# A change to a kernel

A Trainium2 kernel in Tile. Each change is traced through the code before it is run; then its result is given, and at the end why.

## The inputs

From the reference program:

~~~python
D_MODEL = 1024
BATCH = 1
SEQ = 512
DEPTH = 2
SSD_HEADS = 16
SSD_HEAD_DIM = 64
SSD_INNER = SSD_HEADS * SSD_HEAD_DIM
SSD_GROUPS = 2
SSD_STATE = 128
SSD_CONV = 4
SSD_CHUNK = 128
SSD_CONV_CH = SSD_INNER + 2 * SSD_GROUPS * SSD_STATE
SB_HEADS = 16
SB_HEAD_DIM = 64
SB_INNER = SB_HEADS * SB_HEAD_DIM
SB_BLOCK = 128
HY_SPLITS = [SSD_INNER, SSD_INNER + SSD_CONV_CH, SSD_INNER + SSD_CONV_CH + SSD_HEADS,
             SSD_INNER + SSD_CONV_CH + SSD_HEADS + SB_INNER,
             SSD_INNER + SSD_CONV_CH + SSD_HEADS + 2 * SB_INNER]
HY_IN_COLS = SSD_INNER + SSD_CONV_CH + SSD_HEADS + 3 * SB_INNER
HY_MIX = SSD_INNER + SB_INNER
ML_HEADS = 8
ML_QK_DIM = 64
ML_V_DIM = 128
ML_QK = ML_HEADS * ML_QK_DIM
ML_V = ML_HEADS * ML_V_DIM
ML_CHUNK = 128
ML_GATE_CAP = 15.0
ML_SPLITS = [ML_QK, 2 * ML_QK, 2 * ML_QK + ML_V, 2 * ML_QK + 2 * ML_V,
             2 * ML_QK + 2 * ML_V + ML_HEADS]
ML_IN_COLS = 2 * ML_QK + 2 * ML_V + 2 * ML_HEADS
D_FF = 2816
def setup_inputs(seed: int = 0) -> dict:
    key = jax.random.key(seed)
    ks = jax.random.split(key, 24)
    f32 = jnp.float32
    nrm = lambda kk, shape, s: jax.random.normal(kk, shape, f32) * s
    dt0 = jnp.exp(jax.random.uniform(ks[5], (N_EVEN, SSD_HEADS), f32, math.log(1e-3), math.log(1e-1)))
    return {
        "x": nrm(ks[0], (BATCH, SEQ, D_MODEL), 1.0),
        "norm_w": 1.0 + nrm(ks[1], (DEPTH, 2, D_MODEL), 0.02),
        "hy_in_w": nrm(ks[2], (N_EVEN, D_MODEL, HY_IN_COLS), D_MODEL ** -0.5),
        "ssd_conv_w": nrm(ks[3], (N_EVEN, SSD_CONV, SSD_CONV_CH), SSD_CONV ** -0.5),
        "ssd_conv_b": nrm(ks[4], (N_EVEN, SSD_CONV_CH), 0.02),
        "ssd_dt_bias": dt0 + jnp.log(-jnp.expm1(-dt0)),
        "ssd_a_log": jnp.log(jax.random.uniform(ks[6], (N_EVEN, SSD_HEADS), f32, 1.0, 16.0)),
        "ssd_d": 1.0 + nrm(ks[7], (N_EVEN, SSD_HEADS), 0.02),
        "ssd_norm_w": 1.0 + nrm(ks[8], (N_EVEN, SSD_INNER), 0.02),
        "sb_q_norm_w": 1.0 + nrm(ks[9], (N_EVEN, SB_HEAD_DIM), 0.02),
        "sb_k_norm_w": 1.0 + nrm(ks[10], (N_EVEN, SB_HEAD_DIM), 0.02),
        "hy_out_w": nrm(ks[11], (N_EVEN, HY_MIX, D_MODEL), HY_MIX ** -0.5),
        "ml_in_w": nrm(ks[12], (N_ODD, D_MODEL, ML_IN_COLS), D_MODEL ** -0.5),
        "ml_i_b": nrm(ks[13], (N_ODD, ML_HEADS), 0.01),
        "ml_f_b": jnp.linspace(3.0, 6.0, ML_HEADS, dtype=f32) + nrm(ks[14], (N_ODD, ML_HEADS), 0.02),
        "ml_norm_w": 1.0 + nrm(ks[15], (N_ODD, ML_V), 0.02),
        "ml_out_w": nrm(ks[16], (N_ODD, ML_V, D_MODEL), ML_V ** -0.5),
        "ffn_up_w": nrm(ks[17], (DEPTH, D_MODEL, 2 * D_FF), D_MODEL ** -0.5),
        "ffn_conv_w": nrm(ks[18], (DEPTH, FFN_CONV, 2 * D_FF), FFN_CONV ** -0.5),
        "ffn_conv_b": nrm(ks[19], (DEPTH, 2 * D_FF), 0.02),
        "ffn_down_w": nrm(ks[20], (DEPTH, D_FF, D_MODEL), D_FF ** -0.5),
    }
def setup_inputs(seed=0):
    import zlib
    import numpy as np
    out = dict(_drawn_inputs(seed))
    spreads = {}
    factors = {'ssd_conv_b': 2.804,
     'ssd_d': 6.142,
     'ssd_norm_w': 4.189,
     'sb_q_norm_w': 8.0,
     'sb_k_norm_w': 8.0,
     'ml_i_b': 8.0,
     'ml_norm_w': 7.594,
     'ffn_conv_b': 3.175}
    for name, (base, spread) in spreads.items():
        noise = np.random.default_rng([zlib.crc32(name.encode()), seed]).standard_normal(out[name].shape)
        drawn = base * np.exp(spread * noise) if base else spread * noise
        out[name] = __import__('jax').numpy.asarray(drawn.astype(out[name].dtype))
    for name, factor in factors.items():
        out[name] = (out[name] * factor).astype(out[name].dtype)
    return out
~~~

## The kernel

This version passes the check below. Parts that the changes do not touch are left out, as marked.

~~~python
import heapq
import math
import re
import numpy as np
import concourse.bass as bass
import concourse.tile as tile
from concourse import mybir
F32 = mybir.dt.float32
F32R = mybir.dt.float32r
AF = mybir.ActivationFunctionType
ALU = mybir.AluOpType
AX = mybir.AxisListType
PSUM = bass.MemoryType.PSUM
P = 128
T = 512
NB = 4
KD = 8
EPS = 1e-6
NEG = -1e30
FF = 22
DFF = 2816
def _feat(w):
    k, n = w.shape
    return list(w.reshape(k // P, P, n // P, P).transpose(2, 1, 0, 3))
def _tok(w):
    return list(w.reshape(4, 2, P, -1).transpose(0, 2, 1, 3))
# ... lines 27 to 61 left out
def _ffn_units(i, l):
    u = []
    up = _feat(i["ffn_up_w"][l])
    for j in range(FF):
        u += [up[j], up[FF + j]]
    dn = i["ffn_down_w"][l]
    parts = [_feat(dn[a:b]) for a, b in DOWN]
    for c in range(8):
        u += [p[c] for p in parts]
    return u
DOWN = [(0, 1024), (1024, 2048), (2048, 2816)]
X = lambda kind, *ns: [(kind, n) for n in ns]
# ... lines 74 to 88 left out
STEPS = {"ssd": 10, "att": 6, "kqv": 6}
L1_ORDER = [("k", 0), ("q", 0), ("k", 1), ("q", 1), ("v", 0), ("k", 2), ("q", 2), ("k", 3), ("q", 3), ("v", 1)] + [
    ("o", n) for n in range(8)]
def _consts():
    a = np.arange(P)
    ident = np.eye(P)
    tri = (a[:, None] <= a[None, :]).astype(float)
    ones = np.ones((P, P))
    mask_s = np.where(a[None, :] >= a[:, None], 0.0, NEG)
    mask_a = np.where(a[None, :] < a[:, None], 0.0, NEG)
    sel = np.zeros((P, 16))
    sel[a[:16], a[:16]] = 1.0
    sel[32 + a[:16], a[:16]] = 1.0
    scan = np.concatenate([np.zeros((P, 384)), (a[None, :] >= a[:, None]).astype(float)], axis=1)
    return np.concatenate([ident, tri, scan, ones, mask_s, sel, -sel], axis=1).astype(np.float32)
C_ID, C_TRI, C_SCAN, C_ONE, C_MS, C_SEL, C_NSEL, C_N = 0, 128, 256, 768, 896, 1024, 1040, 1056
def _params(i):
    cols, off = [], {}
    def add(name, a):
        off[name] = sum(c.shape[1] for c in cols)
        cols.append(a)
# ... lines 110 to 118 left out
    add("wq", col(np.tile(i["sb_q_norm_w"][0], 2)))
    add("wk", col(np.tile(i["sb_k_norm_w"][0], 2)))
# ... lines 121 to 128 left out
class View:
    def __init__(self, base, shape, chain=()):
        self.base, self.shape, self.chain = base, tuple(shape), chain
    def _then(self, shape, method, *args, **kw):
        return View(self.base, shape, self.chain + ((method, args, kw),))
    def __getitem__(self, idx):
        idx = idx if isinstance(idx, tuple) else (idx,)
        shape = []
        for i, d in enumerate(self.shape):
            if i >= len(idx):
                shape.append(d)
            elif isinstance(idx[i], slice):
                shape.append(len(range(*idx[i].indices(d))))
        return self._then(shape, "__getitem__", idx if len(idx) > 1 else idx[0])
    def rearrange(self, pattern, **sizes):
        side = lambda t: [x.strip("()").split() for x in re.findall(r"\([^)]*\)|\S+", t)]
        left, right = (side(t) for t in pattern.split("->"))
        known = dict(sizes)
        for names, d in zip(left, self.shape):
            have = math.prod(known[n] for n in names if n in known)
            for n in names:
                if n not in known:
                    known[n] = d // have
        return self._then([math.prod(known[n] for n in names) for names in right], "rearrange", pattern, **sizes)
    def bitcast(self, dt):
        return self._then(self.shape, "bitcast", dt)
    def unsqueeze(self, i):
        return self._then(self.shape[:i] + (1,) + self.shape[i:], "unsqueeze", i)
    def broadcast_to(self, shape):
        return self._then(shape, "broadcast_to", shape)
    def real(self):
        ap = self.base.real() if isinstance(self.base, VTile) else self.base
        for method, args, kw in self.chain:
            ap = getattr(ap, method)(*args, **kw)
        return ap
class VTile:
    def __init__(self, pool, shape, dt, tag, name, bufs):
        self.pool, self.shape, self.dt, self.tag, self.name, self.bufs = pool, shape, dt, tag, name, bufs
        self.psum = pool.space == PSUM
        self.made = None
    def real(self):
        if self.made is None:
            kw = {"tag": self.tag, "bufs": self.bufs} if self.tag else {}
            self.made = self.pool.real.tile(list(self.shape), self.dt, name=self.name, **kw)
        return self.made
class Pool:
    def __init__(self, real, bufs, space=None):
        self.real, self.bufs, self.space = real, bufs, space
    def tile(self, shape, dt, tag=None, name=None, bufs=None):
        t = VTile(self, tuple(shape), dt, tag, name, bufs or self.bufs)
        return View(t, shape)
# ... lines 180 to 182 left out
    def __init__(self, rec, name):
        self.rec, self.name = rec, name
    def __getattr__(self, method):
        return lambda *args, **kw: self.rec.add(self.name, method, args, kw)
LATENCY = {("scalar", "vector"): 131, ("vector", "scalar"): 128, ("vector", "vector"): 127, ("scalar", "scalar"): 140,
           ("scalar", "tensor"): 270, ("vector", "tensor"): 202, ("tensor", "scalar"): 197, ("tensor", "vector"): 197}
TABLES = {AF.Exp: 1, AF.Tanh: 1, AF.Sigmoid: 2, AF.Silu: 3}
class Recorder:
    def __init__(self):
        self.calls = []
        for e in ("tensor", "vector", "scalar", "gpsimd", "sync"):
            setattr(self, e, Engine(self, e))
    def add(self, engine, method, args, kw):
        c = Call()
        c.engine, c.method, c.args, c.kw, c.i = engine, method, args, kw, len(self.calls)
        views = [a for a in args if isinstance(a, View)] + [a for a in kw.values() if isinstance(a, View)]
        c.outs, c.ins = views[:1], views[1:]
        c.func = next((a for a in args if a in TABLES), None) if method == "activation" else None
        c.cost = self.cost(c)
        self.calls.append(c)
    @staticmethod
    def cost(c):
        out = c.outs[0]
        n = math.prod(out.shape[1:])
        psum = any(isinstance(v.base, VTile) and v.base.psum for v in c.ins)
        if c.engine == "tensor":
            m = c.ins[0].shape[-1]
            if c.method == "transpose":
                return max(109, 2.5 + n / 1.2)
            if c.ins[0].base.dt == F32R:
                return max(n / 2.4 + 2.5, m * 0.84)
            return max(4 * n / 2.4 + 5, 3.4 * m)
# ... lines 215 to 221 left out
        if c.engine == "scalar":
            ptr = sum(isinstance(c.kw.get(k), View) for k in ("bias", "scale"))
            return (52 if psum else 94) + 0.833 * n + 93.5 * ptr
        if c.engine == "sync":
            return math.prod(out.shape) * 4 / 360.0
        return 60 + 2.0 * n
    def order(self):
        calls = self.calls
        writer, readers, uses, first = {}, {}, {}, {}
        for c in calls:
            preds = {}
            for v in c.ins + c.outs:
                t = v.base
                if not isinstance(t, VTile):
                    continue
                first.setdefault(t, c)
                uses.setdefault(t, set()).add(c.i)
                if t in writer:
                    preds[writer[t]] = True
            ins = [v.base for v in c.ins if isinstance(v.base, VTile)]
            outs = [v.base for v in c.outs if isinstance(v.base, VTile)]
            for t in outs:
                for r in readers.get(t, ()):
                    preds.setdefault(r, False)
            for t in ins:
                readers.setdefault(t, []).append(c.i)
# ... lines 248 to 261 left out
        remaining = {t: len(u) for t, u in uses.items()}
        engines = ("tensor", "vector", "scalar", "gpsimd", "sync")
        free = dict.fromkeys(engines, 0.0)
        soon = {e: [] for e in engines}
        now = {e: [] for e in engines}
        table, done, result = None, {}, []
        def offer(c):
            for t in needs.get(c.i, ()):
                key = (t.pool, t.tag)
                f = freed.setdefault(key, [])
                k = turn[t] - t.bufs
                if k >= len(f):
                    waiting.setdefault((key, k), []).append(c)
                    return
                if k >= 0:
                    c.ready = max(c.ready, f[k] + 100)
            heapq.heappush(soon[c.engine], (c.ready, c.i))
# ... lines 279 to 281 left out
        while len(result) < len(calls):
# ... lines 283 to 296 left out
            if now[e]:
                i = now[e][0]
                if e == "scalar" and TABLES.get(calls[i].func, table) != table:
                    same = [j for j in now[e] if TABLES.get(calls[j].func, table) == table and j < i + SAME_TABLE]
                    i = min(same, default=i)
                now[e].remove(i)
                heapq.heapify(now[e])
# ... lines 304 to 316 left out
            for j in c.succs:
                d = calls[j]
                raw = d.preds[i]
                lag = LATENCY.get((e, d.engine), 150) if raw or e != d.engine else 0
                if e == d.engine == "tensor":
                    lag = 0
                d.ready = max(d.ready, end + lag)
                d.left -= 1
                if d.left == 0:
                    offer(d)
            for t in {v.base for v in c.ins + c.outs if isinstance(v.base, VTile) and v.base.tag}:
                remaining[t] -= 1
                if remaining[t] == 0:
# ... lines 330 to 336 left out
    def issue(self, nc):
        for i in self.order():
            c = self.calls[i]
            r = lambda a: a.real() if isinstance(a, View) else a
            getattr(getattr(nc, c.engine), c.method)(*(r(a) for a in c.args), **{k: r(v) for k, v in c.kw.items()})
SAME_TABLE = 60
W_BUFS = 5
RAW_BUFS = 2
SLOTS = 71
SLOT = 520
class Net:
    def __init__(self, tc, pools, xT, w, sizes, pp, off, cc, out, dbg=None):
# ... lines 349 to 358 left out
        c = self.const.tile([P, C_N], F32, name="cc")
        self.cc, self.cc_src = c, View(cc, cc.shape)
        self.pp = self.const.tile([P, pp.shape[1]], F32, name="pp")
        self.pp_src = View(pp, pp.shape)
        self.ccr = r = self.const.tile([P, 3 * P + 32], F32R, name="ccr")
        self.ident, self.tri, self.ones = c[:, 0:P], c[:, P : 2 * P], c[:, C_ONE : C_ONE + P]
        self.scan_mask = c[:, C_SCAN : C_SCAN + T]
        self.ident_r, self.ones_r, self.mask_s = r[:, 0:P], r[:, P : 2 * P], r[:, 2 * P : 3 * P]
        self.sel, self.nsel = r[:, 3 * P : 3 * P + 16], r[:, 3 * P + 16 : 3 * P + 32]
    def name(self, s):
        self.n += 1
        return f"{s}_{self.n}"
    def slot(self, s="s", dt=F32, n=T):
        return self.slots.tile([P, SLOT], dt, tag="slot", name=self.name(s))[:, 0:n]
    def sm(self, s="m", n=64, dt=F32, tag="sm", bufs=None):
        t = self.small.tile([P, 64], dt, tag=tag, name=self.name(s))
        return t[:, 0:n]
    def ps(self, tag="pj"):
        pool = "proj" if tag == "pj" else "work"
        return self.psp.tile([P, T], F32, tag=pool, name=self.name(tag))
    def param(self, name, n=0, w=1):
        o = self.off[name] + n
        return self.pp[:, o : o + w]
    def show(self, name, ap):
        if self.dbg is not None and name in self.dbg:
            d = self.dbg[name]
            self.nc.sync.dma_start(View(d, d.shape), ap)
    def prefetch(self, held=0):
        nc = self.nc
        while self.wi < len(self.sizes) and len(self.wq) + held < W_BUFS:
# ... lines 389 to 392 left out
            raw = self.wp.tile([P, 1024], F32, tag="raw", bufs=RAW_BUFS, name=self.name("raw"))[:, 0:n]
            nc.sync.dma_start(raw, src)
            if n == P:
                hl = self.wp.tile([P, KD, 32], F32R, tag="hl", bufs=1, name=self.name("hl"))
                rk = raw.rearrange("p (k c) -> p k c", k=KD)
                nc.scalar.copy(hl[:, :, 0:16], rk)
                nc.vector.tensor_tensor(hl[:, :, 16:32], rk, hl[:, :, 0:16].bitcast(F32), op=ALU.subtract)
                self.wq.append((hl, None))
                continue
            hi = self.wp.tile([P, 1024], F32R, tag="hi", bufs=W_BUFS, name=self.name("hi"))[:, 0:n]
            lo = self.wp.tile([P, 1024], F32R, tag="lo", bufs=W_BUFS, name=self.name("lo"))[:, 0:n]
            nc.scalar.copy(hi, raw)
            nc.vector.tensor_tensor(lo, raw, hi.bitcast(F32), op=ALU.subtract)
            self.wq.append((hi, lo))
    def unit(self, held=0):
        self.prefetch(held)
        u = self.wq.pop(0)
        self.prefetch(held + 1)
        return u
    def mm3(self, ps, a, b, start, stop):
        mm = self.nc.tensor.matmul
        mm(ps, a[0], b[0], start=start, stop=False)
        mm(ps, a[0], b[1], start=False, stop=False)
        mm(ps, a[1], b[0], start=False, stop=stop)
    def split(self, src, s="x", n=T):
        hi, lo = self.slot(s + "h", F32R, n), self.slot(s + "l", F32R, n)
        self.nc.scalar.copy(hi, src)
        self.nc.vector.tensor_tensor(lo, src, hi.bitcast(F32), op=ALU.subtract)
        return hi, lo
    def split_scaled(self, src, scale, s="x", n=T):
        hi, lo = self.slot(s + "h", F32R, n), self.slot(s + "l", F32R, n)
        self.nc.scalar.activation(hi, src, AF.Copy, scale=scale)
        self.nc.vector.scalar_tensor_tensor(lo, src, scale, hi.bitcast(F32), op0=ALU.mult, op1=ALU.subtract)
        return hi, lo
    def transpose(self, out, in_):
        k = in_.shape[0]
        self.nc.tensor.transpose(out, in_, self.ident[0:k, 0:k])
    def feat(self, ps, xs, u=None, start=True, stop=True):
        hi, lo = u or self.unit()
        k = hi.shape[-1] // P
        for j in range(k):
            c = slice(j * P, (j + 1) * P)
            self.mm3(ps, (hi[:, c], lo[:, c]), xs[j], start and j == 0, stop and j == k - 1)
    def tok_block(self, ps, xs, us, tb):
        t = slice(tb * P, (tb + 1) * P)
        n = us[0][0].shape[-1] // 2
        for k in range(KD):
            hi, lo = us[k // 2]
            c = slice((k % 2) * n, (k % 2 + 1) * n)
            self.mm3(ps[:, 0:n], (xs[k][0][:, t], xs[k][1][:, t]), (hi[:, c], lo[:, c]), k == 0, k == KD - 1)
    def rsqrt(self, y, x, n):
        v, I32 = self.nc.vector, mybir.dt.int32
        b, m = self.sm("nb", n), self.sm("nm", n)
        v.tensor_scalar(y.bitcast(I32), x.bitcast(I32), 1, None, op0=ALU.logical_shift_right)
        v.tensor_scalar(y.bitcast(I32), y.bitcast(I32), -1, 0x5F3759DF, op0=ALU.mult, op1=ALU.add)
        v.tensor_scalar(m, x, -0.5, None, op0=ALU.mult)
        for _ in range(3):
            v.tensor_tensor(b, y, y, op=ALU.mult)
            v.tensor_tensor(b, b, m, op=ALU.mult)
            v.scalar_tensor_tensor(y, b, 1.5, y, op0=ALU.add, op1=ALU.mult)
    def sumsq_add(self, acc, src, first):
        if first:
            self.nc.scalar.activation(acc, src, AF.Square)
            return
        sq = self.slot("sq")
        self.nc.scalar.activation(sq, src, AF.Square)
        self.nc.vector.tensor_tensor(acc, acc, sq, op=ALU.add)
    def rstd(self, acc, nfeat):
        nc = self.nc
        ps = self.ps("tt")
        parts = self.split(acc, "acc")
        for tb in range(NB):
            for j, p in enumerate(parts):
                nc.tensor.matmul(ps[:, 2 * tb : 2 * tb + 2], p[:, tb * P : (tb + 1) * P], self.ones_r[:, 0:2], start=j == 0, stop=j == 1)
        var, r = self.sm("var", 4, tag="keep"), self.sm("rstd", 4, tag="keep")
        nc.vector.tensor_scalar(var, ps[:, 0 : 2 * NB : 2], 1.0 / nfeat, EPS, op0=ALU.mult, op1=ALU.add)
        nc.gpsimd.tensor_tensor(r, var, self.mhalf[:, 0:NB], op=ALU.pow)
        dg = self.slot("dg")
        nc.vector.tensor_tensor(self.v3(dg, NB), self.ident.unsqueeze(1).broadcast_to([P, NB, P]),
                                r.unsqueeze(2).broadcast_to([P, NB, P]), op=ALU.mult)
        pb = self.ps("tt")
        for j, p in enumerate(self.split(dg, "dg")):
            nc.tensor.matmul(pb, self.ones_r, p, start=j == 0, stop=j == 1)
        rb = self.slot("rb")
        nc.scalar.copy(rb, pb)
        return var, r, rb
    def norm(self, h, wname):
        acc = self.slot("acc")
        xs = [self.split_scaled(h[k], self.param(wname, k), "xn") for k in range(KD)]
        for k in range(KD):
            self.sumsq_add(acc, h[k], k == 0)
        var, r, rb = self.rstd(acc, 1024)
        return xs, var, r, rb
    def log1pexp(self, dst, e, n):
        v = self.nc.vector
        t, s, q, a = (self.sm("l", n) for _ in range(4))
        v.tensor_scalar(t, e, 2.0, None, op0=ALU.add)
        v.reciprocal(t, t)
        v.tensor_tensor(s, e, t, op=ALU.mult)
        v.tensor_tensor(q, s, s, op=ALU.mult)
        v.tensor_scalar(a, q, 1.0 / 17, None, op0=ALU.mult)
        for k in (15, 13, 11, 9, 7, 5, 3):
            v.scalar_tensor_tensor(a, a, 1.0 / k, q, op0=ALU.add, op1=ALU.mult)
        v.scalar_tensor_tensor(a, a, 1.0, s, op0=ALU.add, op1=ALU.mult)
        v.tensor_scalar(dst, a, 2.0, None, op0=ALU.mult)
    def gate_proj(self, xs, rb):
        nc = self.nc
        hl, _ = self.unit()
        ps = self.ps()
        for k in range(KD):
            for j in range(2):
                nc.tensor.matmul(ps[0:32, :], hl[:, k, :], xs[k][j], start=(k == 0 and j == 0), stop=(k == KD - 1 and j == 1))
        g = self.slot("g")
        nc.vector.tensor_tensor(g[0:32, :], ps[0:32, :], rb[0:32, :], op=ALU.mult)
        pt = self.ps("tt")
        for tb in range(NB):
            self.transpose(pt[:, tb * 32 : tb * 32 + 32], g[0:32, tb * P : (tb + 1) * P])
        a = self.slot("ga")
        nc.scalar.copy(a[:, 0:P], pt[:, 0:P])
        a3 = a[:, 0:P].rearrange("p (b c) -> p b c", b=NB)
        r = self.sm("gp", 64)
        nc.vector.tensor_tensor(r.rearrange("p (b c) -> p b c", b=NB), a3[:, :, 0:16], a3[:, :, 16:32], op=ALU.add)
        return r
    def v3(self, ap, b):
        return ap.rearrange("p (b c) -> p b c", b=b)
    def ssd_gates(self, x):
        nc = self.nc
        e, ab, dt, da = self.sm("e"), self.sm("ab"), self.sm("dt", tag="keep"), self.sm("da", tag="keep")
        nc.vector.scalar_tensor_tensor(ab, x, -1.0, x, op0=ALU.mult, op1=ALU.max)
        nc.scalar.activation(e, ab, AF.Exp, scale=-1.0)
        self.log1pexp(dt, e, 64)
        nc.vector.scalar_tensor_tensor(dt, x, 0.0, dt, op0=ALU.max, op1=ALU.add)
        ea = self.sm("ea", 16)
        nc.scalar.activation(ea, self.param("rows", 16, 16), AF.Exp)
        nc.vector.scalar_tensor_tensor(self.v3(da, NB), self.v3(dt, NB), -1.0,
                                       ea.unsqueeze(1).broadcast_to([P, NB, 16]), op0=ALU.mult, op1=ALU.mult)
        ps = self.ps("tt")
        nc.tensor.matmul(ps[:, 0:64], self.tri, da, start=True, stop=True)
        nc.tensor.matmul(ps[:, 64:128], self.ones, da, start=True, stop=True)
        self.nacs, self.eacs, self.cd = (self.sm(s, tag="keep") for s in ("nacs", "eacs", "cd"))
        nc.vector.tensor_scalar(self.nacs, ps[:, 0:64], -1.0, None, op0=ALU.mult)
        nc.scalar.activation(self.eacs, ps[:, 0:64], AF.Exp)
        nc.scalar.activation(self.cd, ps[:, 64:128], AF.Exp)
        de = self.sm("de")
        nc.vector.tensor_tensor(de, ps[:, 64:128], self.nacs, op=ALU.add)
        nc.scalar.activation(de, de, AF.Exp)
        self.dt = dt
        self.dtd = self.sm("dtd", tag="keep")
        nc.vector.tensor_tensor(self.dtd, dt, de, op=ALU.mult)
        pf = self.ps("tt")
        for c in range(NB):
            nc.tensor.matmul(pf[0:16, c * P : (c + 1) * P], da[:, c * 16 : c * 16 + 16], self.tri, start=True, stop=True)
        self.acs = self.slot("acs", F32R)
        nc.gpsimd.memset(self.acs.bitcast(F32)[0:64, :], 0.0)
        nc.scalar.copy(self.acs[0:16, :], pf[0:16, :])
        nc.vector.tensor_tensor(self.acs[32:48, :], pf[0:16, :], self.acs[0:16, :].bitcast(F32), op=ALU.subtract)
    def xbc_tile(self, xs, rb, n):
        nc = self.nc
        ps = self.ps()
        self.feat(ps, xs)
        u, c = self.slot("u"), self.slot("c")
        nc.vector.tensor_tensor(u, ps, rb, op=ALU.mult)
        nc.scalar.activation(c, u, AF.Identity, scale=self.param("cw3", n), bias=self.param("cb", n))
        for d in (1, 2, 3):
            nc.vector.scalar_tensor_tensor(c[:, d:T], u[:, 0 : T - d], self.param(f"cw{3 - d}", n), c[:, d:T],
                                           op0=ALU.mult, op1=ALU.add)
        nc.scalar.activation(c, c, AF.Silu)
        return c
    def ssd_bc(self, b, c):
        nc = self.nc
        bs, cs = self.split(b, "b"), self.split(c, "c")
        pt = self.ps("tt")
        for k in range(3):
            self.transpose(pt[:, k * P : (k + 1) * P], b[:, k * P : (k + 1) * P])
        bt = self.split(pt[:, 0:384], "bt", 384)
        pc = self.ps("yy")
        for k in range(NB):
            s = slice(k * P, (k + 1) * P)
            self.mm3(pc[:, s], (bs[0][:, s], bs[1][:, s]), (cs[0][:, s], cs[1][:, s]), True, True)
        cb = self.slot("cb")
        nc.scalar.copy(cb, pc)
        return cs, bt, cb
    def ssd_quad(self, q, xs, cs, bt, cb):
        nc, v = self.nc, self.nc.vector
        def hs(ap, c0, n, h0, nh):
            return ap.rearrange("p (b c) -> p b c", b=NB)[:, c0 : c0 + n, h0 : h0 + nh].unsqueeze(3).broadcast_to([P, n, nh, 64])
        v4 = lambda ap, nh: ap.rearrange("p (b c d) -> p b c d", c=nh, d=64)
        h0 = 4 * q
        pick = lambda t, c: t[c // 2][:, (c % 2) * 256 : (c % 2) * 256 + 256]
        pick2 = lambda t, c: (pick([x[0] for x in t], c), pick([x[1] for x in t], c))
        xe, xd = [self.slot("xe"), self.slot("xe", n=256)], []
        for k in range(2):
            pt = self.ps("tt")
            for c in range(NB):
                self.transpose(pt[:, c * P : (c + 1) * P], xs[k][:, c * P : (c + 1) * P])
            b, h = self.slot("xd"), h0 + 2 * k
            for j, n in ((0, 2), (1, 1)):
                o = xe[j].rearrange("p (b c d) -> p b c d", c=4, d=64)[:, :, 2 * k : 2 * k + 2, :]
                v.tensor_tensor(o, v4(pt[:, j * 256 : j * 256 + n * P], 2), hs(self.dtd, 2 * j, n, h, 2), op=ALU.mult)
            v.tensor_tensor(v4(b, 2), v4(pt, 2), hs(self.dt, 0, 4, h, 2), op=ALU.mult)
            xd.append(b)
            yield
        xe = [self.split(xe[0], "xe"), self.split(xe[1], "xe", 256)]
        blk = lambda t, c: (t[0][:, c * P : (c + 1) * P], t[1][:, c * P : (c + 1) * P])
        ps = [self.ps("yy"), self.ps("yy")]
        for c in range(3):
            self.mm3(pick(ps, c), blk(bt, c), pick2(xe, c), True, True)
        st = [self.slot("st"), self.slot("st", n=256)]
        nc.scalar.copy(pick(st, 0), pick(ps, 0))
        for c in (1, 2):
            o = pick(st, c)
            v.tensor_tensor(v4(o, 4), v4(pick(st, c - 1), 4), hs(self.cd, c, 1, h0, 4), op=ALU.mult)
            v.tensor_tensor(o, pick(ps, c), o, op=ALU.add)
        ss = [self.split(st[0], "st"), self.split(st[1], "st", 256)]
        yield
        ps = [self.ps("yy"), self.ps("yy")]
        for c in range(3):
            self.mm3(pick(ps, c), blk(cs, c + 1), pick2(ss, c), True, True)
        yo = [self.slot("yo"), self.slot("yo", n=256)]
        for j, n in ((0, 2), (1, 1)):
            v.tensor_tensor(v4(yo[j], 4), v4(ps[j][:, 0 : n * 256], 4), hs(self.eacs, 2 * j + 1, n, h0, 4), op=ALU.mult)
        yield
        for k in range(2):
            x, d = xs[k], self.split(xd[k], "xd")
            y = self.slot("y")
            for e in range(2):
                h = h0 + 2 * k + e
                pe = self.ps("zz")
                nc.tensor.matmul(pe, self.sel[0:64, h : h + 1].broadcast_to([64, P]), self.acs[0:64, :], start=True, stop=False)
                nc.tensor.matmul(self.v3(pe, NB), self.ident_r, self.mask_s.unsqueeze(1).broadcast_to([P, NB, P]), start=False, stop=True)
                m = self.slot("E")
                for c in range(NB):
                    nc.scalar.activation(m[:, c * P : (c + 1) * P], pe[:, c * P : (c + 1) * P], AF.Exp,
                                         bias=self.nacs[:, c * 16 + h : c * 16 + h + 1])
                v.tensor_tensor(m, m, cb, op=ALU.mult)
                ms = self.split(m, "M")
                py = self.ps("yy")
                for c in range(NB):
                    f = slice(c * P + e * 64, c * P + e * 64 + 64)
                    self.mm3(py[0:64, c * P : (c + 1) * P], (d[0][:, f], d[1][:, f]), blk(ms, c), True, True)
                nc.scalar.copy(y[e * 64 : e * 64 + 64, :], py[0:64, :])
                yield
            pt = self.ps("tt")
            for c in range(3):
                self.transpose(pt[:, (c + 1) * P : (c + 2) * P], pick(yo, c)[:, k * P : (k + 1) * P])
            v.tensor_tensor(y[:, P:T], pt[:, P:T], y[:, P:T], op=ALU.add)
            v.scalar_tensor_tensor(x, x, self.param("D", 2 * q + k), y, op0=ALU.mult, op1=ALU.add)
            yield
    def z_tile(self, xs, rb, n, y, acc, first):
        nc = self.nc
        ps = self.ps()
        self.feat(ps, xs)
        z, s = self.slot("z"), self.slot("zs")
        nc.vector.tensor_tensor(z, ps, rb, op=ALU.mult)
        nc.scalar.activation(s, z, AF.Sigmoid)
        nc.vector.tensor_tensor(y, z, y, op=ALU.mult)
        nc.vector.tensor_tensor(y, y, s, op=ALU.mult)
        self.sumsq_add(acc, y, first)
    def kqv(self, xs, ev, r, pr, dt=None):
        nc, v = self.nc, self.nc.vector
        us = [self.unit(held=j) for j in range(4)]
        st = [self.slot("kqs"), self.slot("kqs")]
        vh, vl = self.slot("Vh", F32R), self.slot("Vl", F32R)
        raw = [self.slot("Vr"), self.slot("Vr")] if dt is not None else None
        for tb in range(NB):
# ... lines 658 to 662 left out
            if raw:
# ... lines 664 to 666 left out
                v.scalar_tensor_tensor(dt[:, tb * 16 : tb * 16 + 16], both[:, P : P + 16], rt, self.param("rows", 0, 16), op0=ALU.mult, op1=ALU.add)
            nc.scalar.activation(vh[:, b], src, AF.Copy, scale=rt)
            v.scalar_tensor_tensor(vl[:, b], src, rt, vh[:, b].bitcast(F32), op0=ALU.mult, op1=ALU.subtract)
            yield
        ss, f = self.sm("ss", 16), self.sm("f", 16)
        for j in range(2):
            sq = self.slot("sq")
            nc.scalar.activation(sq, st[j], AF.Square)
            v.tensor_reduce(ss[:, 8 * j : 8 * j + 8], self.v3(sq, 8), axis=AX.X, op=ALU.add)
        v.scalar_tensor_tensor(self.v3(ss, NB), self.v3(ss, NB), 1.0 / 64, ev.unsqueeze(2).broadcast_to([P, NB, 4]),
                               op0=ALU.mult, op1=ALU.add)
        self.rsqrt(f, ss, 16)
        for j in range(2):
            v.tensor_tensor(self.v3(st[j], 8), self.v3(st[j], 8), f[:, 8 * j : 8 * j + 8].unsqueeze(2).broadcast_to([P, 8, 64]), op=ALU.mult)
        yield
        pk, pq = self.ps("tt"), self.ps("tt")
# ... lines 683 to 687 left out
        for e in range(2):
# ... lines 689 to 691 left out
            nc.scalar.copy(kh[other], pk[own])
            v.tensor_tensor(kl[own], pk[own], kh[own].bitcast(F32), op=ALU.subtract)
            nc.scalar.activation(q[own], pq[own], AF.Copy, scale=self.wqk[own])
            v.scalar_tensor_tensor(q[other], pq[own], self.wqk[own], q[own].bitcast(F32), op0=ALU.mult, op1=ALU.subtract)
            K.append(kh)
            Q.append(q)
        self.kqv_of[pr] = (K, kl, Q, (vh, vl))
        yield
    def sb_pair(self, pr):
# ... lines 701 to 704 left out
        for e in range(2):
            rows = slice(e * 64, e * 64 + 64)
            py = self.ps("yy")
            for seg in ((0, 1), (2,), (3,)):
                pz = self.ps("zz")
                n, spans = 0, []
                for tb in seg:
# ... lines 712 to 714 left out
                    t = slice(tb * P, (tb + 1) * P)
                    nc.tensor.matmul(o, Q[e][:, t], K[e][:, 0:w], start=True, stop=False)
                    nc.tensor.matmul(o, Q[e][rows, t], kl[rows, 0:w], start=False, stop=True)
                    n += w
                gt, wt = self.slot("gt"), self.slot("wt")
                nc.scalar.activation(gt[:, 0:n], pz[:, 0:n], AF.Sigmoid, scale=-1.0)
                nc.scalar.activation(wt[:, 0:n], pz[:, 0:n], AF.Sigmoid)
                for tb, a, w in spans:
                    b = a + w
                    d = wt[:, b - P : b]
                    nc.gpsimd.affine_select(d, in_=d, compare_op=ALU.is_gt, fill=0.0, base=0, pattern=[[-1, P]], channel_multiplier=1)
                    rev, one = gt[:, a + 1 : b][:, ::-1], self.scan_mask[:, T - w + 1 : T][:, ::-1]
                    nc.vector.tensor_tensor_scan(rev, rev, one, 1.0, op0=ALU.mult, op1=ALU.max)
# ... lines 728 to 740 left out
    def ml_gates(self, xs, rb):
        nc, v = self.nc, self.nc.vector
        x = self.gate_proj(xs, rb)
        x3 = self.v3(x, NB)
        v.tensor_tensor(x3, x3, self.param("rows", 32, 16).unsqueeze(1).broadcast_to([P, NB, 16]), op=ALU.add)
        nc.scalar.activation(x, x, AF.Tanh, scale=1.0 / 15.0)
        v.tensor_scalar(x, x, 15.0, None, op0=ALU.mult)
        k3 = lambda t: t.rearrange("p (b c) -> p b c", b=NB)
        fc, ab, e, lf = (self.sm(s, 32) for s in ("fc", "ab", "e", "lf"))
        v.tensor_scalar(k3(fc), x3[:, :, 8:16], 0.0, None, op0=ALU.min)
        v.scalar_tensor_tensor(k3(ab), x3[:, :, 8:16], -1.0, x3[:, :, 8:16], op0=ALU.mult, op1=ALU.max)
        nc.scalar.activation(e, ab, AF.Exp, scale=-1.0)
        self.log1pexp(lf, e, 32)
        v.tensor_tensor(lf, fc, lf, op=ALU.subtract)
        ps = self.ps("tt")
        nc.tensor.matmul(ps[:, 0:32], self.tri, lf, start=True, stop=True)
        for c in range(NB):
            nc.tensor.matmul(ps[0:8, 32 + c : 33 + c], lf[:, c * 8 : c * 8 + 8], self.ones[:, 0:1], start=True, stop=True)
        b, g = self.sm("b", 32), self.sm("g", 4)
        v.tensor_copy(b, ps[:, 0:32])
        v.tensor_copy(g[0:8, :], ps[0:8, 32:36])
        d = self.sm("d", 32, tag="keep")
        v.tensor_tensor(k3(d), x3[:, :, 0:8], k3(b), op=ALU.subtract)
        pd = self.ps("tt")
        for c in range(NB):
            self.transpose(pd[0:8, c * P : (c + 1) * P], d[:, c * 8 : c * 8 + 8])
        M, mp = self.slot("M"), self.sm("mp", 8)
        dT = self.slot("dT")
        nc.scalar.copy(dT[0:8, :], pd[0:8, :])
        v.memset(mp[0:8, 0:1], 0.0)
        for c in range(NB):
            s = slice(c * P, (c + 1) * P)
            v.tensor_tensor_scan(M[0:8, s], dT[0:8, s], dT[0:8, s], mp[0:8, c : c + 1], op0=ALU.max, op1=ALU.max)
            v.tensor_copy(mp[0:8, 4 + c : 5 + c], M[0:8, c * P + P - 1 : c * P + P])
            if c < 3:
                v.tensor_tensor(mp[0:8, c + 1 : c + 2], g[0:8, c : c + 1], mp[0:8, 4 + c : 5 + c], op=ALU.add)
        self.mhl = self.slot("mhl", F32R)
        nc.gpsimd.memset(self.mhl.bitcast(F32)[0:64, :], 0.0)
        nc.scalar.copy(self.mhl[0:8, :], M[0:8, :])
        v.tensor_tensor(self.mhl[32:40, :], M[0:8, :], self.mhl[0:8, :].bitcast(F32), op=ALU.subtract)
        dg = self.sm("dg", 64)
        v.tensor_tensor(dg[0:8, :].rearrange("p (b c) -> p b c", b=8), self.ident[0:8, 0:8].unsqueeze(1).broadcast_to([8, 8, 8]),
                        mp[0:8, 0:8].unsqueeze(2).broadcast_to([8, 8, 8]), op=ALU.mult)
        pm = self.ps("tt")
        for c in range(NB):
            self.transpose(pm[:, c * 8 : c * 8 + 8], M[0:8, c * P : (c + 1) * P])
        nc.tensor.matmul(pm[:, 64:128], self.ones[0:8, :], dg[0:8, :], start=True, stop=True)
        mb = self.sm("mb", 64)
        v.tensor_copy(mb, pm[:, 64:128])
        self.wint, self.emt, self.eend, self.aold = (self.sm(s, 32, tag="keep") for s in ("wint", "emt", "eend", "aold"))
        v.tensor_tensor(self.wint, mb[:, 0:32], pm[:, 0:32], op=ALU.subtract)
        v.tensor_tensor(self.emt, b, pm[:, 0:32], op=ALU.add)
        v.tensor_tensor(self.eend, d, mb[:, 32:64], op=ALU.subtract)
        v.tensor_tensor(self.aold, mb[:, 0:32], mb[:, 32:64], op=ALU.subtract)
        for t, s in ((self.wint, 1.0), (self.emt, -1.0), (self.eend, 1.0), (self.aold, 1.0)):
            nc.scalar.activation(t, t, AF.Exp, scale=s)
        self.d = d
    def ml_k(self, xs, rb, n):
        ps = self.ps()
        self.feat(ps, xs)
        k = self.slot("k")
        self.nc.vector.tensor_tensor(k, ps, rb, op=ALU.mult)
        self.mk[n] = (k, self.split(k, "k"))
    def ml_q(self, xs, rb, n):
        ps = self.ps()
        self.feat(ps, xs)
        q = self.slot("q")
        self.nc.vector.scalar_tensor_tensor(q, ps, 0.125, rb, op0=ALU.mult, op1=ALU.mult)
        self.mq[n] = self.split(q, "q")
    def ml_v(self, xs, r, half):
        nc = self.nc
        us = [self.unit(held=j) for j in range(4)]
        self.mv[half] = []
        for tb in range(NB):
            ps = self.ps()
            self.tok_block(ps, xs, us, tb)
            hi, lo = self.slot("vh", F32R, SLOT), self.slot("vl", F32R, SLOT)
            h3, l3, p3 = self.v3(hi, 4), self.v3(lo, 4), self.v3(ps, 4)
            rt = r[:, tb : tb + 1]
            nc.gpsimd.memset(h3[:, :, 128:129].bitcast(F32), 1.0)
            nc.gpsimd.memset(h3[:, :, 129:130].bitcast(F32), 0.0)
            nc.gpsimd.memset(l3[:, :, 128:130].bitcast(F32), 0.0)
            nc.scalar.activation(h3[:, :, 0:128], p3, AF.Copy, scale=rt)
            nc.vector.scalar_tensor_tensor(l3[:, :, 0:128], p3, rt, h3[:, :, 0:128].bitcast(F32), op0=ALU.mult, op1=ALU.subtract)
            self.mv[half].append((h3, l3))
            yield
    def ml_core(self, half):
        nc, v = self.nc, self.nc.vector
        V = self.mv[half]
        hc = lambda ap, c, n=4: ap[:, c * 8 + half * 4 : c * 8 + half * 4 + n]
        sws = []
        for hh in range(4):
            h = half * 4 + hh
            pr, rows = h // 2, slice((h % 2) * 64, (h % 2) * 64 + 64)
            (_, kk), qq = self.mk[pr], self.mq[pr]
            pe = self.ps("zz")
            nc.tensor.matmul(pe, self.nsel[0:64, h : h + 1].broadcast_to([64, P]), self.mhl[0:64, :], start=True, stop=False)
            nc.tensor.matmul(self.v3(pe, NB), self.ident_r, self.mask_s.unsqueeze(1).broadcast_to([P, NB, P]), start=False, stop=True)
            E = self.slot("E")
            for c in range(NB):
                nc.scalar.activation(E[:, c * P : (c + 1) * P], pe[:, c * P : (c + 1) * P], AF.Exp,
                                     bias=self.d[:, c * 8 + h : c * 8 + h + 1])
            px = self.ps("yy")
            for c in range(NB):
                s = slice(c * P, (c + 1) * P)
                self.mm3(px[:, s], (kk[0][rows, s], kk[1][rows, s]), (qq[0][rows, s], qq[1][rows, s]), True, True)
            v.tensor_tensor(E, px, E, op=ALU.mult)
            sws.append(self.split(E, "sw"))
            yield
        kws = []
        for c in range(3):
            pt = self.ps("tt")
            for k in range(2):
                self.transpose(pt[:, k * P : (k + 1) * P], self.mk[half * 2 + k][0][:, c * P : (c + 1) * P])
            a = self.slot("kw", n=256)
            v.tensor_tensor(self.v3(a, 4), self.v3(pt[:, 0:256], 4), hc(self.eend, c).unsqueeze(2).broadcast_to([P, 4, 64]), op=ALU.mult)
            kws.append(self.split(a, "kw", 256))
        yield
        C, Cs = None, None
        outs = []
        for c in range(NB):
            s = slice(c * P, (c + 1) * P)
            num = self.slot("num", n=SLOT)
            n3 = self.v3(num, 4)
            for par in range(2):
                heads = (par, par + 2)
                pi = self.ps("yy")
                for j, hh in enumerate(heads):
                    self.mm3(pi[:, j * 130 : j * 130 + 130], (sws[hh][0][:, s], sws[hh][1][:, s]), (V[c][0][:, hh], V[c][1][:, hh]), True, True)
                nc.scalar.copy(n3[:, par::2, :], self.v3(pi[:, 0:260], 2))
                if c > 0:
                    po = self.ps("zz")
                    rows = slice(par * 64, par * 64 + 64)
                    for j, hh in enumerate(heads):
                        qq = self.mq[half * 2 + j]
                        self.mm3(po[:, j * 130 : j * 130 + 130], (qq[0][rows, s], qq[1][rows, s]),
                                 (Cs[0][rows, j * 130 : j * 130 + 130], Cs[1][rows, j * 130 : j * 130 + 130]), True, True)
                    for j, hh in enumerate(heads):
                        v.scalar_tensor_tensor(n3[:, hh, :], po[:, j * 130 : j * 130 + 130], hc(self.wint, c)[:, hh : hh + 1],
                                               n3[:, hh, :], op0=ALU.mult, op1=ALU.add)
            if c < 3:
                new = self.slot("C", n=260)
                for j in range(2):
                    pst = self.ps("yy")
                    vv = lambda x: x[:, 2 * j : 2 * j + 2, :].rearrange("p a b -> p (a b)")
                    kc = slice(j * P, (j + 1) * P)
                    self.mm3(pst[:, 0:260], (kws[c][0][:, kc], kws[c][1][:, kc]), (vv(V[c][0]), vv(V[c][1])), True, True)
                    for par in range(2):
                        rows = slice(par * 64, par * 64 + 64)
# ... lines 890 to 896 left out
                C = new
                Cs = self.split(C, "C", 260)
            r, ss, f = self.sm("r", 4), self.sm("ss", 4), self.sm("f", 4)
            v.scalar_tensor_tensor(r, n3[:, :, 128], -1.0, n3[:, :, 128], op0=ALU.mult, op1=ALU.max)
            v.tensor_tensor(r, r, hc(self.emt, c), op=ALU.max)
            v.reciprocal(r, r)
            sq = self.slot("sq")
            nc.scalar.activation(self.v3(sq, 4), n3[:, :, 0:128], AF.Square)
            v.tensor_reduce(ss, self.v3(sq, 4), axis=AX.X, op=ALU.add)
            v.tensor_tensor(ss, ss, r, op=ALU.mult)
            v.tensor_tensor(ss, ss, r, op=ALU.mult)
            v.tensor_scalar(ss, ss, 1.0 / 128, EPS, op0=ALU.mult, op1=ALU.add)
            nc.gpsimd.tensor_tensor(f, ss, self.mhalf[:, 0:4], op=ALU.pow)
            v.tensor_tensor(f, f, r, op=ALU.mult)
            hm = self.slot("hm")
            v.tensor_tensor(self.v3(hm, 4), n3[:, :, 0:128], f.unsqueeze(2).broadcast_to([P, 4, P]), op=ALU.mult)
            outs.append(hm)
            yield
        self.hm[half] = outs
    def ml_o(self, xs, rb, n):
        nc = self.nc
        ps = self.ps()
        self.feat(ps, xs)
        o = self.slot("o")
        nc.vector.tensor_tensor(o, ps, rb, op=ALU.mult)
        nc.scalar.activation(o, o, AF.Sigmoid)
        self.so[n] = o
    def ml_y(self, h):
        nc = self.nc
        half, hh = h // 4, h % 4
        pt = self.ps("tt")
        for c in range(NB):
            self.transpose(pt[:, c * P : (c + 1) * P], self.hm[half][c][:, hh * P : (hh + 1) * P])
        y = self.so[h]
        nc.vector.scalar_tensor_tensor(y, pt, self.param("mn", h), y, op0=ALU.mult, op1=ALU.mult)
        return self.split(y, "my")
    def ffn(self, l, h, last):
# ... lines 934 to 936 left out
        for j in range(FF):
            cc = []
            for part in range(2):
# ... lines 940 to 943 left out
                nc.vector.tensor_tensor(u, ps, rb, op=ALU.mult)
                nc.scalar.activation(c, u, AF.Identity, scale=self.param(f"fw{l}2", n), bias=self.param(f"fb{l}", n))
                for d in (1, 2):
                    nc.vector.scalar_tensor_tensor(c[:, d:T], u[:, 0 : T - d], self.param(f"fw{l}{2 - d}", n), c[:, d:T],
# ... lines 948 to 962 left out
    def load_x(self, a=0, b=KD):
        h = []
        for k in range(a, b):
            t = self.slot("h")
            self.nc.sync.dma_start(t, self.xT[k])
            h.append(t)
        return h
    def run(self):
        nc = self.nc
        self.mhalf = self.const.tile([P, 8], F32, name="mhalf")
# ... lines 973 to 980 left out
        self.wqk = self.const.tile([P, 1], F32, name="wqk")
        nc.vector.scalar_tensor_tensor(self.wqk, self.param("wq"), 0.125, self.param("wk"), op0=ALU.mult, op1=ALU.mult)
        xs, var, r, rb = self.norm(h, "nw00")
        del h
        ev = self.sm("ev", 4, tag="keep")
        nc.vector.tensor_scalar(ev, var, EPS, None, op0=ALU.mult)
        self.kqv_of, self.ysb = {}, {}
        xt, S = {}, {}
        def item(kind, n):
# ... lines 990 to 994 left out
            elif kind == "kqv":
                dt = self.sm("dtx") if n == 0 else None
                for k, _ in enumerate(self.kqv(xs, ev, r, n, dt)):
                    if n == 0 and k == NB - 1:
# ... lines 999 to 1021 left out
        def items(xs):
            for x in xs:
                yield from item(*x)
# ... lines 1025 to 1036 left out
        S.clear()
        self.ffn(0, h, False)
        for c in range(8):
            self.show(f"h2{c}", h[c])
# ... lines 1041 to 1060 left out
        for c in range(8):
# ... lines 1062 to 1064 left out
            self.show(f"h3{c}", h[c])
        self.ffn(1, h, True)
def drain(g):
    for _ in g:
        pass
def weave(a, na, b, nb):
    ia = ib = 0
    while a is not None or b is not None:
        if a is not None and (b is None or ia * nb <= ib * na):
            ia += 1
            if next(a, "end") == "end":
                a = None
        else:
            ib += 1
            if next(b, "end") == "end":
                b = None
def build(tc, xT, w, sizes, pp, off, cc, out, dbg=None):
    with tc.tile_pool(name="const", bufs=1) as const, tc.tile_pool(name="wp", bufs=1) as wp, \
            tc.tile_pool(name="slots", bufs=SLOTS) as slots, tc.tile_pool(name="small", bufs=12) as small, \
            tc.tile_pool(name="psp", bufs=4, space=PSUM) as psp:
        pools = Pool(const, 1), Pool(wp, 1), Pool(slots, SLOTS), Pool(small, 12), Pool(psp, 4, PSUM)
        net = Net(tc, pools, xT, w, sizes, pp, off, cc, out, dbg)
        net.run()
        with tc.manual_schedule():
            net.nc.issue(tc.nc)
        return net.nc
def prepare(inputs):
    i = {k: np.asarray(v) for k, v in inputs.items()}
    units = _units(i)
    sizes = [u.size // P for u in units]
    w = np.concatenate([u.reshape(-1) for u in units])
    pp, off = _params(i)
    xT = np.ascontiguousarray(i["x"][0].T).reshape(KD, P, T)
    return {"xT": xT, "w": w, "pp": pp, "cc": _consts()}, sizes, off
def kernel(**inputs):
    import concourse.bacc as bacc
    from concourse.bass_utils import run_bass_kernel_spmd
    arrays, sizes, off = prepare(inputs)
    nc = bacc.Bacc("TRN2", target_bir_lowering=False, num_devices=1)
    aps = {k: nc.dram_tensor(f"in_{k}", a.shape, F32, kind="ExternalInput").ap() for k, a in arrays.items()}
    out = nc.dram_tensor("out_h", (KD, P, T), F32, kind="ExternalOutput").ap()
    with tile.TileContext(nc) as tc:
        build(tc, aps["xT"], aps["w"], sizes, aps["pp"], off, aps["cc"], out)
    res = run_bass_kernel_spmd(nc, [{f"in_{k}": a for k, a in arrays.items()}], core_ids=[0])
    got = np.asarray(res.results[0]["out_h"])
    return np.ascontiguousarray(got.reshape(KD * P, T).T)[None]
~~~

## The check

Each version is built for the chip and then run in the instruction-level simulator with its race detector on. The run must end, and the outputs must be finite and agree with the reference within bounds. A version can fail by a data race, a semaphore race, a deadlock, NaN or inf, wrong values, a read of memory that it has not written, or a refusal by the build. The simulator fills memory that was never written with NaN and refuses most reads of bytes that still belong to an earlier tile. Tile gives a tile its slot at its first write; tiles of one tag take their slots in the order in which the code first writes them, while other ready work may be reordered; a deadlock over slots is found when the kernel is built.

## Change 1, to the kernel above

~~~diff
--- before.py
+++ after.py
@@ -515,6 +515,9 @@
         return r
     def v3(self, ap, b):
         return ap.rearrange("p (b c) -> p b c", b=b)
+    def keep_causal(self, a):
+        a3 = self.v3(a, NB)
+        self.nc.gpsimd.affine_select(a3, in_=a3, compare_op=ALU.is_ge, fill=0.0, base=0, pattern=[[0, NB], [1, P]], channel_multiplier=-1)
     def ssd_gates(self, x):
         nc = self.nc
         e, ab, dt, da = self.sm("e"), self.sm("ab"), self.sm("dt", tag="keep"), self.sm("da", tag="keep")
@@ -529,12 +532,12 @@
         ps = self.ps("tt")
         nc.tensor.matmul(ps[:, 0:64], self.tri, da, start=True, stop=True)
         nc.tensor.matmul(ps[:, 64:128], self.ones, da, start=True, stop=True)
-        self.nacs, self.eacs, self.cd = (self.sm(s, tag="keep") for s in ("nacs", "eacs", "cd"))
-        nc.vector.tensor_scalar(self.nacs, ps[:, 0:64], -1.0, None, op0=ALU.mult)
+        self.pacs, self.eacs, self.cd = (self.sm(s, tag="keep") for s in ("pacs", "eacs", "cd"))
+        nc.vector.tensor_copy(self.pacs, ps[:, 0:64])
         nc.scalar.activation(self.eacs, ps[:, 0:64], AF.Exp)
         nc.scalar.activation(self.cd, ps[:, 64:128], AF.Exp)
         de = self.sm("de")
-        nc.vector.tensor_tensor(de, ps[:, 64:128], self.nacs, op=ALU.add)
+        nc.vector.tensor_tensor(de, ps[:, 64:128], self.pacs, op=ALU.subtract)
         nc.scalar.activation(de, de, AF.Exp)
         self.dt = dt
         self.dtd = self.sm("dtd", tag="keep")
@@ -571,6 +574,7 @@
             self.mm3(pc[:, s], (bs[0][:, s], bs[1][:, s]), (cs[0][:, s], cs[1][:, s]), True, True)
         cb = self.slot("cb")
         nc.scalar.copy(cb, pc)
+        self.keep_causal(cb)
         return cs, bt, cb
     def ssd_quad(self, q, xs, cs, bt, cb):
         nc, v = self.nc, self.nc.vector
@@ -618,12 +622,12 @@
             for e in range(2):
                 h = h0 + 2 * k + e
                 pe = self.ps("zz")
-                nc.tensor.matmul(pe, self.sel[0:64, h : h + 1].broadcast_to([64, P]), self.acs[0:64, :], start=True, stop=False)
-                nc.tensor.matmul(self.v3(pe, NB), self.ident_r, self.mask_s.unsqueeze(1).broadcast_to([P, NB, P]), start=False, stop=True)
+                nc.tensor.matmul(pe, self.sel[0:64, h : h + 1].broadcast_to([64, P]), self.acs[0:64, :], start=True, stop=True)
                 m = self.slot("E")
                 for c in range(NB):
-                    nc.scalar.activation(m[:, c * P : (c + 1) * P], pe[:, c * P : (c + 1) * P], AF.Exp,
-                                         bias=self.nacs[:, c * 16 + h : c * 16 + h + 1])
+                    nc.scalar.activation(m[:, c * P : (c + 1) * P], pe[:, c * P : (c + 1) * P], AF.Relu, scale=-1.0,
+                                         bias=self.pacs[:, c * 16 + h : c * 16 + h + 1])
+                nc.scalar.activation(m, m, AF.Exp, scale=-1.0)
                 v.tensor_tensor(m, m, cb, op=ALU.mult)
                 ms = self.split(m, "M")
                 py = self.ps("yy")
@@ -794,7 +798,8 @@
         v.tensor_tensor(self.aold, mb[:, 0:32], mb[:, 32:64], op=ALU.subtract)
         for t, s in ((self.wint, 1.0), (self.emt, -1.0), (self.eend, 1.0), (self.aold, 1.0)):
             nc.scalar.activation(t, t, AF.Exp, scale=s)
-        self.d = d
+        self.nd = self.sm("nd", 32, tag="keep")
+        v.tensor_scalar(self.nd, d, -1.0, None, op0=ALU.mult)
     def ml_k(self, xs, rb, n):
         ps = self.ps()
         self.feat(ps, xs)
@@ -834,12 +839,13 @@
             pr, rows = h // 2, slice((h % 2) * 64, (h % 2) * 64 + 64)
             (_, kk), qq = self.mk[pr], self.mq[pr]
             pe = self.ps("zz")
-            nc.tensor.matmul(pe, self.nsel[0:64, h : h + 1].broadcast_to([64, P]), self.mhl[0:64, :], start=True, stop=False)
-            nc.tensor.matmul(self.v3(pe, NB), self.ident_r, self.mask_s.unsqueeze(1).broadcast_to([P, NB, P]), start=False, stop=True)
+            nc.tensor.matmul(pe, self.nsel[0:64, h : h + 1].broadcast_to([64, P]), self.mhl[0:64, :], start=True, stop=True)
             E = self.slot("E")
             for c in range(NB):
-                nc.scalar.activation(E[:, c * P : (c + 1) * P], pe[:, c * P : (c + 1) * P], AF.Exp,
-                                     bias=self.d[:, c * 8 + h : c * 8 + h + 1])
+                nc.scalar.activation(E[:, c * P : (c + 1) * P], pe[:, c * P : (c + 1) * P], AF.Relu, scale=-1.0,
+                                     bias=self.nd[:, c * 8 + h : c * 8 + h + 1])
+            nc.scalar.activation(E, E, AF.Exp, scale=-1.0)
+            self.keep_causal(E)
             px = self.ps("yy")
             for c in range(NB):
                 s = slice(c * P, (c + 1) * P)
~~~

### Trace

1. The diff, hunk by hunk.
 - (a) A new method `keep_causal(a)` views a [128,512] SBUF slot as [128,4,128] and issues one in-place `gpsimd.affine_select`.
 - (b) `ssd_gates` replaces `nacs` (negated cumulative sum) by `pacs` (the sum itself), tag "keep", and changes `de` from an add to a subtract.
 - (c) `ssd_bc` masks `cb` after its copy out of PSUM.
 - (d) `ssd_quad` drops the mask matmul on `pe`, splits Exp into a biased Relu per chunk and one whole-slot Exp.
 - (e) `ml_gates` replaces `self.d = d` by a new "keep" tile `self.nd`, equal to −d.
 - (f) `ml_core` makes the same substitution as (d), then masks `E`.
 No PSUM tag, slot count or semaphore is added by hand.

2. `keep_causal` geometry. The affine value at partition p, block b, column c is 0 + (−1)·p + 0·b + 1·c, so `is_ge` keeps c − p ≥ 0 and fills 0 elsewhere. At p=0 every column stays; at p=64 columns 64..127 of each of 4 blocks stay; at p=127 only column 127 stays. The old mask was `np.where(a[None, :] >= a[:, None], 0.0, NEG)`: column ≥ row is allowed. The two triangles agree, diagonal included.

3. Is the operand legal on GpSimd? Both callers pass a `self.slot(...)` tile, which is SBUF; the rule that GpSimd cannot touch PSUM is therefore not met. The instruction already exists in `sb_pair` with a 2-D tile and pattern `[[-1, P]]`; here the pattern has two entries, [0,4] and [1,128], matching the two free dims of shape (128,4,128). The Trainium skill does not say whether a zero step is allowed in this pattern; it is only an affine coefficient and the access pattern of the data itself stays dense. Small residual doubt.

4. Does the recorder see the select as a write and a read? `add` gathers positional views, then keyword views: `outs = views[:1]` is `a3`, `ins` is `in_`. Both resolve to the same base VTile, so the scalar copy before and the vector multiplies after become predecessors and successors. Part of `order` is left out, but the printed lines register writers for each view in `c.ins + c.outs`, and Tile derives its own cross-engine dependencies. The [P,4,128] shape gives cost 60 + 2·512, a scheduling figure only.

5. Do the eight Q7 cores need an extra wait? The Trainium skill's GPSIMD engine page warns that consecutive Pool instructions are not a barrier when a core reads partitions that another core wrote. The select works in place, so core k reads and writes only 16k..16k+15. Its input comes from ScalarE (`nc.scalar.copy(cb, pc)` or the Exp), a cross-engine edge that Tile semaphores cover. The neighbouring Pool calls, such as the `memset` of `mhl` and the `pow` on small tiles, touch other tiles.

6. `pacs`. `nc.vector.tensor_copy(self.pacs, ps[:, 0:64])` writes all 64 columns. `de` formerly was total + (−acs); now it is `ps[:, 64:128]` minus `pacs`, with one PSUM operand and one SBUF operand, which VectorE permits. Same value. The printed readers of `nacs` were `de` and the bias in `ssd_quad`; both are renamed. The left-out lines of `run`/`item` could name it, but nothing printed suggests so.

7. SSD exponent. `pe[s,t]` is acs_t for every partition, since `sel` picks row h and row 32+h of `acs`. The old result was exp(acs_t − acs_s). The new one is Relu(−acs_t + acs_s), then exp of its negative. Is acs_s − acs_t nonnegative wherever it matters? `da` is dt times −exp(a_log) with dt a softplus, so acs falls with t, and for t ≥ s the difference is ≥ 0 up to rounding. Relu leaves it, and the Exp recovers the old value. For t < s the difference is negative, Relu gives 0 and Exp gives 1: finite, no overflow. On the diagonal about 0 gives about 1.

8. Who zeroes the upper half in SSD, now that m is 1 there? `v.tensor_tensor(m, m, cb, op=ALU.mult)` with `cb` masked. Orientation: `mm3(pc[:, s], bs, cs)` has B stationary, so partitions are s and columns t, the same as `pe`. One masked `cb` per group serves all its heads; `ssd_bc` returns it after the select. The products are exact zeros at t < s.

9. Bias index first, middle, last: `c * 16 + h` runs from 0 (c=0,h=0) through 2·16+7=39 to 3·16+15=63, within 64 columns. The layout of `pacs` is that of `nacs`.

10. PSUM flags in (d) and (f). The only matmul now carries `start=True, stop=True` and writes all 512 columns of a full bank on 128 partitions, so the Relu reads written data. Removing the second matmul removes no wait that others need: the Relu now depends on the one writer.

11. mLSTM exponent. `nsel` gives pe = −M_t. The old result was exp(d_s − M_t). The new one is Relu(M_t − d_s), with bias `nd` = −d_s and scale −1. The scan uses max on both ops, `tensor_tensor_scan(M, dT, dT, mp[c], max, max)`, so M_t ≥ d_s for every s ≤ t in the chunk. Relu is again the identity on the causal part, up to the rounding of the split M. For t < s the value may be anything ≥ 0; Exp yields (0,1], which `keep_causal(E)` zeroes before `E` is multiplied by `px`. `px` is K-stationary, partitions s, columns t: the triangle is right.

12. `nd` as a tile. `v.tensor_scalar(self.nd, d, -1.0, ...)` writes all 32 columns; reads use `c * 8 + h`, 0 to 31. It is written before `ml_core`, whose order follows `ml_gates`, as `self.d` did.

13. Could one more "keep" tile exhaust 12 buffers? Layer 0 tiles (var, rstd, ev, dt, da, pacs, eacs, cd, dtd) plus norms precede it. In layer 1 the printed set is var, rstd, d, wint, emt, eend, aold, nd: eight. Buffers taken by a later tile are those of layer 0 tiles whose readers come earlier in the code. Moreover `d` now ends at `nd` rather than inside `ml_core`. No circular wait appears. Space is unchanged because the tag already owns its 12 buffers.

14. ScalarE details. Relu from PSUM with a [128,1] bias and immediate scale is an ordinary activation, and the Trainium skill's ScalarE page lists Relu as present in every table set. `TABLES` lacks Relu, so `c.func` is None and the table choice is unaffected. The whole-slot Exp in place follows four slice writes on the same tile, ordered by Tile.

15. Weighing. No fault is found. The riskiest new access is the two-dimensional in-place select on `cb` and `E`, closed by `pattern=[[0, NB], [1, P]], channel_multiplier=-1` matching the mask triangle. The clamp is closed by the sign of `da` and by the running maximum. Forecast: the version should pass, with remaining doubt about builder rules on the select and left-out readers of the renamed fields.

Verdict before the run: it passes the check (chance of passing: 90 in 100).

### Result

The version passed the check.

## Why change 1 passed

A near version produced NaN or inf:

~~~text
NonfiniteError: dt.float32@zz_200_916_set+384:[[512, 128], [1, 128]]_acted has 1 nonfinite elements, 0.006103515625%
~~~

From that version to this one:

~~~diff
--- before.py
+++ after.py
@@ -533,10 +533,10 @@
         nc.tensor.matmul(ps[:, 0:64], self.tri, da, start=True, stop=True)
         nc.tensor.matmul(ps[:, 64:128], self.ones, da, start=True, stop=True)
-        self.nacs, self.eacs, self.cd = (self.sm(s, tag="keep") for s in ("nacs", "eacs", "cd"))
-        nc.vector.tensor_scalar(self.nacs, ps[:, 0:64], -1.0, None, op0=ALU.mult)
+        self.pacs, self.eacs, self.cd = (self.sm(s, tag="keep") for s in ("pacs", "eacs", "cd"))
+        nc.vector.tensor_copy(self.pacs, ps[:, 0:64])
         nc.scalar.activation(self.eacs, ps[:, 0:64], AF.Exp)
         nc.scalar.activation(self.cd, ps[:, 64:128], AF.Exp)
         de = self.sm("de")
-        nc.vector.tensor_tensor(de, ps[:, 64:128], self.nacs, op=ALU.add)
+        nc.vector.tensor_tensor(de, ps[:, 64:128], self.pacs, op=ALU.subtract)
         nc.scalar.activation(de, de, AF.Exp)
         self.dt = dt
@@ -626,7 +626,8 @@
                 m = self.slot("E")
                 for c in range(NB):
-                    nc.scalar.activation(m[:, c * P : (c + 1) * P], pe[:, c * P : (c + 1) * P], AF.Exp,
-                                         bias=self.nacs[:, c * 16 + h : c * 16 + h + 1])
-                v.scalar_tensor_tensor(m, m, 3e38, cb, op0=ALU.min, op1=ALU.mult)
+                    nc.scalar.activation(m[:, c * P : (c + 1) * P], pe[:, c * P : (c + 1) * P], AF.Relu, scale=-1.0,
+                                         bias=self.pacs[:, c * 16 + h : c * 16 + h + 1])
+                nc.scalar.activation(m, m, AF.Exp, scale=-1.0)
+                v.tensor_tensor(m, m, cb, op=ALU.mult)
                 ms = self.split(m, "M")
                 py = self.ps("yy")
@@ -798,5 +799,6 @@
         for t, s in ((self.wint, 1.0), (self.emt, -1.0), (self.eend, 1.0), (self.aold, 1.0)):
             nc.scalar.activation(t, t, AF.Exp, scale=s)
-        self.d = d
+        self.nd = self.sm("nd", 32, tag="keep")
+        v.tensor_scalar(self.nd, d, -1.0, None, op0=ALU.mult)
     def ml_k(self, xs, rb, n):
         ps = self.ps()
@@ -841,6 +843,7 @@
             E = self.slot("E")
             for c in range(NB):
-                nc.scalar.activation(E[:, c * P : (c + 1) * P], pe[:, c * P : (c + 1) * P], AF.Exp,
-                                     bias=self.d[:, c * 8 + h : c * 8 + h + 1])
+                nc.scalar.activation(E[:, c * P : (c + 1) * P], pe[:, c * P : (c + 1) * P], AF.Relu, scale=-1.0,
+                                     bias=self.nd[:, c * 8 + h : c * 8 + h + 1])
+            nc.scalar.activation(E, E, AF.Exp, scale=-1.0)
             self.keep_causal(E)
             px = self.ps("yy")
~~~

With the additive mask gone, the exponent at t < s is no longer pushed to −1e30. There acs_t − acs_s is positive: `da` is dt times `-1.0` times `ea`, so acs falls along a chunk, and an unmasked Exp can exceed fp32 range. Masking afterwards comes too late, because the Exp itself has already written the value.

The line that keeps it right is `AF.Relu, scale=-1.0` with bias `self.pacs`. It forms max(acs_s − acs_t, 0), and the following `nc.scalar.activation(m, m, AF.Exp, scale=-1.0)` therefore stays between 0 and 1. On the causal side the clamp changes nothing beyond rounding. The masked `cb` then turns the ones at t < s into zeros.

The near version applied Exp straight to `pe` with bias `nacs` and clamped later with `3e38`, `op0=ALU.min`. Its message names a `zz` PSUM tile at +384, [128,128], "_acted": the activation of the last chunk, c = 3, had one nonfinite element. The clamp on `m` came after the activation that the check refused. The `zz` tag also serves other tiles, so the SSD site is likely rather than named. The rule, that an activation result must be finite, comes from the message.

On a chip. No chip run of this version is shown, and a pass in the simulator leaves that open.

The trace in hindsight. The forecast was right. Steps 7 and 8 decided it: the Relu bounds the exponent and the masked `cb` zeroes t < s. Step 11 gives the same for `E` through the running maximum. The index ranges recount: `c * 16 + h` ends at 63, `c * 8 + h` at 31.

Step 13's two lists of "keep" tiles recount to nine and eight, both under 12.

Step 3's doubt about the zero pattern step is settled for the build and simulator, as is step 6's about unseen readers of `nacs`. Steps 4 and 13 leaned on left-out lines.

To carry over. When an additive mask before an Exp is replaced by zeroing afterwards, check the range of the exponent at the masked positions: it must be bounded before the Exp, since a later clamp or select does not stop the activation from producing a nonfinite value.
